# Transformer block: forgetting and stick-breaking attention, then product-key expert feed-forward

A Trainium2 kernel in raw Bass, and a series of changes to it. Each change is traced through the code, then its result is given.

Weight units stream through two `raw` slots: the sync engine loads them, the scalar engine's `split_hi` and gpsimd's `split_lo` divide each into a high and a low part, and the tensor engine multiplies the parts in `gemm` or `chunk_unit`. The counts `raw_loaded`, `hi_done`, `lo_done` and `unit_done` carry each unit along this chain. After eight forgetting and eight stick-breaking heads, `chunk_unit` applies `w_out` and `score_pe` scores the product keys. Three token blocks then go through all experts densely, with gates built by `gate_batch` in `banks[6]` and `banks[7]`, while the last block fetches only its chosen rows by `gather`, in two row buffers counted by `gathered` and `gather_used`. All order between engines comes from explicit semaphore waits.

## The inputs

The reference program's inputs, by name, type and shape:

~~~text
x: float32 [1, 512, 2048]
attn_norm_g: float32 [1, 2048]
w_in: float32 [1, 2048, 7176]
b_forget: float32 [1, 8]
q_norm_g: float32 [1, 128]
k_norm_g: float32 [1, 128]
w_out: float32 [1, 2048, 2048]
ffn_norm_g: float32 [1, 2048]
w_peer_q: float32 [1, 2048, 2048]
peer_sub_keys: float32 [1, 8, 2, 128, 128]
peer_u: float32 [1, 16384, 2048]
peer_v: float32 [1, 16384, 2048]
~~~

## The kernel

This version passes the check below. Parts that the changes do not touch are left out, as marked.

~~~python
from contextlib import ExitStack
import concourse.bass as bass
from concourse import mybir
F32 = mybir.dt.float32
F32R = mybir.dt.float32r
BF16 = mybir.dt.bfloat16
U32 = mybir.dt.uint32
ALU = mybir.AluOpType
ACT = mybir.ActivationFunctionType
AX = mybir.AxisListType
P = 128
T = 512
D = 2048
TB = T // P
KC = D // P
HD = 128
NFOX = 8
NSB = 8
HEADS = NFOX + NSB
PH = 8
TOPK = 16
NKEYS = 128
GRP = 4
NGRP = NKEYS // GRP
CH = D // 512
LAG = 9
DB = TB - 1
TD = DB * P
NMAIN = NGRP - LAG
GT = 32
NGC = TD // GT
SLOTS = PH * TOPK
TILES0, TILES = 6, 10
GM = 5
GTAIL = (2, 1)
G_TAIL0 = GM * NMAIN
EPS = 1e-6
SCALE = float(HD) ** -0.5
LOWEST = -3.0e38
MASKED = -1.0e30
N_FOX = 1
N_SB = N_FOX + 4 * NFOX
N_OUT = N_SB + 3 * NSB
N_PQ = N_OUT + CH * (HEADS // 4)
N_PRO = N_PQ + 2 * PH
N_MAIN = N_PRO + GRP * LAG
N_TAIL = N_MAIN + 2 * GRP * NMAIN
N_END = N_TAIL + GRP * LAG
assert TILES0 + DB * TILES == GRP * LAG
assert G_TAIL0 + (LAG // 2) * sum(GTAIL) + 1 == SLOTS
M_PQ = N_OUT
M_PRO = M_PQ + 2 * PH
M_MAIN = M_PRO + GRP * LAG
TOPK_STEPS = 21
FOX_OFF = [P * i * (i + 1) // 2 for i in range(TB + 1)]
COL_OFF = [0]
for _j in range(TB):
    COL_OFF.append(COL_OFF[-1] + P * (TB - _j))
TRI = FOX_OFF[TB]
def build(nc, x, attn_g, w_in, b_forget, q_g, k_g, w_out, ffn_g, ffn_row, w_pq, sub_keys, u, v, u_rows,
          v_rows, out):
    ctx = ExitStack()
    with ctx:
        def sb(name, shape, dt=F32):
            return ctx.enter_context(nc.sbuf_tensor(name, shape, dt))
        def sem(name):
            return ctx.enter_context(nc.semaphore(name))
        score_dram = nc.dram_tensor("score_scratch", [TB, P, 2 * PH * NKEYS], F32, kind="Internal").ap()
        gate_dram = nc.dram_tensor("gate_scratch", [NGC, P, NKEYS * GT], F32, kind="Internal").ap()
        act_dram = nc.dram_tensor("act_scratch", [NKEYS, P, TD], F32, kind="Internal").ap()
# ... lines 71 to 96 left out
        def at(o, n, parts=P):
            return arena[0:parts, o:o + n]
# ... lines 99 to 144 left out
        banks = [ctx.enter_context(nc.psum_tensor(f"bank{b}", [P, 512], F32)) for b in range(8)]
        gemm_bank = [banks[4], banks[5]]
        CHUNK_BANKS = [[banks[6], banks[7], banks[4], banks[5]], banks[0:4]]
        DENSE_BANKS = [[banks[6], banks[7], banks[3]], banks[0:3]]
# ... lines 149 to 230 left out
        block = ctx.enter_context(nc.Block())
        def load(sp, k, src, i=0, stride=0):
            s = k % 2
            if isinstance(i, int) and k + stride * i < 2:
                pass
            else:
                sp.wait_ge(lo_done, k - 1 + stride * i)
            sp.dma_start(raw[s][:], src).then_inc(raw_loaded[s], 16)
        def split_hi(act, k, i=0, stride=0):
            s = k % 2
            act.wait_ge(raw_loaded[s], 16 * (k // 2 + 1) + 8 * stride * i)
            if not (isinstance(i, int) and k + stride * i < 2):
                act.wait_ge(unit_done, k - 1 + stride * i)
            nc.scalar.activation(wh[s][:], raw[s][:], ACT.Copy).then_inc(hi_done, 1)
        def split_lo(pool, k, i=0, stride=0):
            s = k % 2
            pool.wait_ge(hi_done, k + 1 + stride * i)
            nc.gpsimd.tensor_tensor(wl[s][:], raw[s][:], wh[s][:].bitcast(F32),
                                    ALU.subtract).then_inc(lo_done, 1)
        def gemm(pe, k, m, i=0, stride=0, mstride=0, width=T, between=None):
            s, b = k % 2, m % 2
            w_h = wh[s][:].rearrange("p (c e) -> p c e", e=P)
            w_l = wl[s][:].rearrange("p (c e) -> p c e", e=P)
            pe.wait_ge(lo_done, k + 1 + stride * i)
            if not (isinstance(i, int) and m + mstride * i < 2):
                pe.wait_ge(freed[b], m // 2 + (mstride // 2) * i)
            dst = gemm_bank[b][:, 0:width]
            for c in range(KC):
                nc.tensor.matmul(dst, w_h[:, c], xh[:, c, 0:width], start=(c == 0), stop=False)
                nc.tensor.matmul(dst, w_h[:, c], xl[:, c, 0:width], start=False, stop=False)
                last = nc.tensor.matmul(dst, w_l[:, c], xh[:, c, 0:width], start=False,
                                        stop=(c == KC - 1))
                if c == KC - 1:
                    last.then_inc(unit_done, 1)
                if between is not None and c % 2 == 1:
                    between(c // 2)
        def chunk_unit(pe, k, set_, first, final, a_hi, a_lo, prev, i=0, stride=0):
            s = k % 2
            w_h = wh[s][:].rearrange("p (e n) -> p e n", e=GRP)
            w_l = wl[s][:].rearrange("p (e n) -> p e n", e=GRP)
            pe.wait_ge(lo_done, k + 1 + stride * i)
            for e in range(GRP):
                for tb, bank in enumerate(set_):
                    rows_ = slice(tb * P, tb * P + P)
                    begin = first and e == 0
                    end = final and e == GRP - 1
                    if begin:
                        prev(tb)
                    nc.tensor.matmul(bank[:], a_hi(e)[:, rows_], w_h[:, e], start=begin, stop=False)
                    nc.tensor.matmul(bank[:], a_hi(e)[:, rows_], w_l[:, e], start=False, stop=False)
                    mm = nc.tensor.matmul(bank[:], a_lo(e)[:, rows_], w_h[:, e], start=False, stop=end)
                    if end and tb < len(set_) - 1:
                        mm.then_inc(chunk_done, 1)
            mm.then_inc(unit_done, 1)
        def add_chunk(dve, k, done, c, set_, i=0, stride=0, dstride=0):
            for tb, bank in enumerate(set_):
                if tb < len(set_) - 1:
                    dve.wait_ge(chunk_done, done + tb + 1 + dstride * i)
                else:
                    dve.wait_ge(unit_done, k + 1 + stride * i)
                dst = acc[:, tb, c * 512:(c + 1) * 512] if isinstance(c, int) else \
                    acc[:, tb, bass.ds(c * 512, 512)]
                nc.vector.tensor_tensor(dst, bank[:], dst, ALU.add).then_inc(chunk_out, 1)
# ... lines 294 to 311 left out
        def norm_hi(act, z, tb):
            for a in range(4):
                g = 16 * z + 4 * tb + a
                act.wait_ge(gained, g + 1)
                nc.scalar.activation(xh[:, 4 * a:4 * a + 4, tb * P:(tb + 1) * P],
                                     scaled[g % 2].rearrange("p (c t) -> p c t", c=4),
                                     ACT.Copy).then_inc(xh_done, 1)
# ... lines 319 to 368 left out
        def zero(n):
            return isinstance(n, int) and n <= 0
        def wait_from(eng, s, n):
            if not zero(n):
                eng.wait_ge(s, n)
        def wait_apart(eng, s, n):
# ... lines 375 to 380 left out
            if eng.engine == nc.gpsimd.engine:
                nc.gpsimd.tensor_tensor(own, ones[:, 0:1], ones[:, 0:1], ALU.mult)
            else:
                nc.vector.memset(own, 0.0)
        def evacuated(eng, m, i=0, ms=0):
            eng.wait_ge(freed[m % 2], m // 2 + 1 + (ms // 2) * i)
        def fox_at(buf, i):
            return buf[:, FOX_OFF[i]:FOX_OFF[i + 1]]
        def col_at(buf, j):
            return buf[:, COL_OFF[j]:COL_OFF[j + 1]]
        def mixed_at(h):
            if isinstance(h, int):
                return mixed[:, h * T:(h + 1) * T]
            return mixed[:, bass.ds(h * T, T)]
        @block.sync
        def _(sp):
            for tb in range(TB):
                sp.dma_start(acc[:, tb, :], x[tb * P:(tb + 1) * P, :]).then_inc(x_loaded, 16)
            sp.dma_start(gains[:, 0, :], attn_g).then_inc(const_loaded, 16)
            sp.dma_start(gains[:, 1, :], ffn_g).then_inc(const_loaded, 16)
            sp.dma_start(qk_gain[:, 0:1], q_g).then_inc(const_loaded, 16)
            sp.dma_start(qk_gain[:, 1:2], k_g).then_inc(const_loaded, 16)
            sp.dma_start(bf[:], b_forget).then_inc(const_loaded, 16)
            for n in range(3):
                load(sp, n, w_in[n])
            with sp.Fori(0, (N_OUT - 3) // 2) as i:
                for k in (3, 4):
                    load(sp, k, w_in[i * 2 + k], i, 2)
            load(sp, N_OUT, w_out[0])
            load(sp, N_OUT + 1, w_out[1])
            load(sp, N_OUT + 2, w_out[2])
            load(sp, N_OUT + 3, w_out[3])
            for tb in range(TB):
                sp.wait_ge(mix_lo, tb + 1)
                sp.dma_start(acc[:, tb, :], x[tb * P:(tb + 1) * P, :]).then_inc(x_loaded, 16)
            sp.dma_start(gain_row, ffn_row.partition_broadcast(P)).then_inc(const_loaded, 16)
            with sp.Fori(0, 6) as i:
                for k in (4, 5):
                    load(sp, N_OUT + k, w_out[i * 2 + k], i, 2)
            load(sp, N_PQ, w_pq[0])
            load(sp, N_PQ + 1, w_pq[1])
            sp.wait_ge(xl_done, 32)
            sp.dma_start(keysT, sub_keys).then_inc(keys_loaded, 16)
            def store_scores(j0, i=0):
                j = j0 + 2 * i
                sp.wait_ge(score_out, j + 1)
                sp.dma_start(score_dram_j[j], s_out[j0 % 2].rearrange("p (b n) -> p b n", b=TB)
                             ).then_inc(score_stored[j0 % 2], 16)
            load(sp, N_PQ + 2, w_pq[2])
            with sp.Fori(0, 6) as i:
                for k in (3, 4):
                    load(sp, N_PQ + k, w_pq[i * 2 + k], i, 2)
                    store_scores(k - 3, i)
            load(sp, N_PQ + 15, w_pq[15])
            store_scores(12)
            load(sp, N_PRO, u[0])
            store_scores(13)
            load(sp, N_PRO + 1, u[1])
            store_scores(14)
            store_scores(15)
            def store_h(et, m, slot, i=0, ms=0):
                evacuated(sp, m, i, ms)
                sp.dma_start(act_dram[et], h_out[slot]).then_inc(h_stored[slot], 16)
            for s in range(2):
                sp.wait_ge(score_stored[s], 16 * PH)
            sp.sem_inc(gate_stored, 16)
            for s in range(2):
                sp.sem_inc(h_stored[s], 16)
            sp.sem_inc(gather_used, 2)
            sp.wait_ge(xtok_done, 1)
            sp.dma_start(s_cur, score_dram[TB - 1]).then_inc(cur_loaded, 16)
            for k in range(TILES0):
                load(sp, N_PRO + k + 2, u[k + 2])
                store_h(k, M_PRO + k, k % 2)
            sp.wait_ge(topk_step, TOPK_STEPS)
            sp.dma_start(s_cur, score_dram[0]).then_inc(cur_loaded, 16)
            with sp.Fori(0, DB) as t:
                for j in range(TILES):
                    k = TILES0 + j
                    if j >= TILES - 3:
                        q = j - (TILES - 3)
                        sp.wait_ge(gate_out, t * 32 + 8 * q + 10)
                        sp.dma_start(gate_dram[t * 4 + q], gate_piece).then_inc(gate_stored, 16)
                    load(sp, N_PRO + k + 2, u[t * TILES + (k + 2)], t, TILES)
                    if j == TILES - 4:
                        sp.wait_ge(topk_step, t * TOPK_STEPS + 2 * TOPK_STEPS)
                        sp.dma_start(s_cur, score_dram[t + 1]).then_inc(cur_loaded, 16)
                    store_h(t * TILES + k, M_PRO + k, k % 2, t, TILES)
                sp.wait_ge(gate_out, t * 32 + 34)
                sp.dma_start(gate_dram[t * 4 + 3], gate_piece).then_inc(gate_stored, 16)
            def load_group(g):
                for s in range(2):
                    sp.wait_ge(h_stored[s], g * 32 + 48)
                sp.dma_start(h_grp.rearrange("p (e t) -> p e t", e=GRP), act_groups[g]).then_inc(grp_loaded, 16)
                sp.dma_start(g_grp.rearrange("p (c n) -> p c n", c=NGC), gate_groups[g]).then_inc(grp_loaded, 16)
            sp.wait_ge(gate_stored, 16 * NGC + 16)
            sp.wait_ge(chosen_done, 1 + DB)
            sp.wait_ge(cur_loaded, 16 * (2 + DB))
            load_group(0)
            def main_sp(g, last):
                for k in range(8):
# ... lines 482 to 484 left out
                    elif kk < 8:
                        src = v[g * 4 + (kk - 4)]
                    elif not last:
                        src = u[g * 4 + (GRP * (LAG + 1) + kk - 8)]
                    else:
                        src = v[g * 4 + 4 + (kk - 8)]
                    load(sp, N_MAIN + kk, src, g, 8)
                    if k < 4:
                        store_h(g * 4 + (GRP * LAG + k), M_MAIN + k, k % 2, g, 4)
# ... lines 494 to 499 left out
            def tail_sp(i, r):
                sp.wait_ge(w_lo, i * 8 + 4 * (NMAIN + r + 1))
                load_group(i * 2 + (NMAIN + 1 + r))
                for c in range(CH):
                    load(sp, N_TAIL + 4 * r + c + 2, v[i * 8 + (4 * NMAIN + 4 * r + c + 2)], i, 8)
            with sp.Fori(0, LAG // 2) as i:
                tail_sp(i, 0)
# ... lines 507 to 518 left out
        def _(pool):
# ... lines 520 to 554 left out
            def gather(table, idx, j, q, i=0, qs=0):
                wait_apart(pool, gather_used, q + 1 + qs * i)
                nc.gpsimd.indirect_dma_start(
                    out=rows_g[q % 2], out_offset=None, in_=table,
                    in_offset=bass.IndirectOffsetOnAxis(ap=idx[:, j:j + 1], axis=0)
                ).then_inc(gathered[q % 2], 16)
            def group_gathers(ns, q0, grp, i=0, qs=0, gs=0):
                def issue(j):
                    if j == 0:
                        wait_apart(pool, idx_u_ready, grp + 1 + gs * i)
                    if j == ns:
                        wait_apart(pool, idx_v_ready, grp + 1 + gs * i)
                    gather(u_rows if j < ns else v_rows, idx_u if j < ns else idx_v, j % ns, q0 + j, i, qs)
                return issue
            pool.wait_ge(gate_stored, 16 * NGC + 16)
            first = group_gathers(GM, 0, 0)
            first(0)
            def main_pool(g, nxt):
                mine = group_gathers(GM, 0, 0, g, 2 * GM, 1)
                for k in range(8):
                    split_lo(pool, N_MAIN + k + 1, g, 8)
                    for j in ((1,), (2,), (3, 4), (5,), (6,), (7, 8), (9,), ())[k]:
                        mine(j)
                nxt(0)
            with pool.Fori(0, NMAIN - 1) as g:
                main_pool(g, group_gathers(GM, 2 * GM, 1, g, 2 * GM, 1))
            main_pool(NMAIN - 1, group_gathers(GTAIL[0], 2 * G_TAIL0, NMAIN))
            def tail_pool(i, nxt):
                q0 = 2 * G_TAIL0
                even = group_gathers(GTAIL[0], q0, NMAIN, i, 6, 2)
                odd = group_gathers(GTAIL[1], q0 + 4, NMAIN + 1, i, 6, 2)
                for c in range(CH):
                    split_lo(pool, N_TAIL + c + 1, i, 8)
                    if c < CH - 1:
# ... lines 589 to 595 left out
            def even_start(i, n):
                return group_gathers(GTAIL[0], 2 * G_TAIL0 + 6 * n, NMAIN + 2 * n, i, 6, 2)
# ... lines 598 to 600 left out
            tail_pool(LAG // 2 - 1, final)
            split_lo(pool, N_END - 3)
            final(1)
            split_lo(pool, N_END - 2)
            split_lo(pool, N_END - 1)
        @block.scalar
        def _(act):
# ... lines 608 to 612 left out
            def forget_act():
                evacuated(act, 0)
                nc.scalar.activation(ftmp, flog, ACT.Abs).then_inc(act_step, 1)
                act.wait_ge(act_step, 1)
                nc.scalar.activation(ftmp, ftmp, ACT.Exp, scale=-1.0).then_inc(act_step, 1)
                act.wait_ge(act_step, 2)
                nc.scalar.activation(ftmp, ftmp, ACT.Ln, bias=ones[0:PH, 0:1]).then_inc(act_step, 1)
            def gate_act(p):
                act.wait_ge(unit_done, p * 4 + 5)
                wait_from(act, mixed_done, p)
                nc.scalar.activation(gT, gemm_bank[0][:], ACT.Exp, scale=-1.0).then_inc(freed[0], 1)
            def exp_act(p):
                wait_from(act, pt_done, p * 4)
                for i in range(TB):
                    act.wait_ge(nmax_done, p * 4 + i + 1)
                    nc.scalar.activation(fox_at(prob, i), banks[i][:, 0:(i + 1) * P], ACT.Exp,
                                         bias=fox_stat[:, i:i + 1],
                                         accum_out=fox_stat[:, 4 + i:5 + i]).then_inc(exp_done, 1)
            def square_act(h, c):
                act.wait_ge(freed[(1 + c) % 2], h * 2 + (1 + c) // 2 + 1)
                wait_from(act, qk_normed, h * 2)
                nc.scalar.activation([q_sq, k_sq][c], [q_raw, k_raw][c], ACT.Square).then_inc(sq_done, 1)
            def value_act(k, i=0, stride=0):
                act.wait_ge(unit_done, k + 1 + stride * i)
                nc.scalar.activation(vT, gemm_bank[k % 2][:], ACT.Copy).then_inc(freed[k % 2], 1)
            def rms_act(h):
                for c, buf in enumerate((q_sq, k_sq)):
                    act.wait_ge(ss_done, h * 2 + c + 1)
                    nc.scalar.activation(buf, banks[c][:], ACT.Sqrt, bias=eps[:, 0:1],
                                         scale=1.0 / HD).then_inc(rms_done, 1)
# ... lines 643 to 661 left out
            def query_act(k, i=0):
                act.wait_ge(unit_done, k + 1 + 6 * i)
                nc.scalar.activation(qn, gemm_bank[k % 2][:], ACT.Copy, scale=SCALE).then_inc(freed[k % 2], 1)
# ... lines 665 to 673 left out
            def weight_act(s):
                for j in range(TB):
                    act.wait_ge(tri_done, s * 4 + j + 1)
                    nc.scalar.activation(col_at(probT, j), banks[j][:, 0:(TB - j) * P],
                                         ACT.Exp).then_inc(at_done, 1)
# ... lines 679 to 701 left out
            softplus_act(NSB - 1)
            act.wait_ge(unit_done, N_OUT)
            def mix_split(k):
                act.wait_ge(mixed_done, 4 * k + 4)
                nc.scalar.activation(xh[:, 4 * k:4 * k + 4, :].rearrange("p a b -> p (a b)"),
                                     mixed[:, k * D:(k + 1) * D], ACT.Copy).then_inc(mix_hi, 1)
# ... lines 708 to 716 left out
            def query_out(k, m, i=0):
                act.wait_ge(unit_done, k + 1 + 2 * i)
                nc.scalar.activation(qp[(m - M_PQ) % 2], gemm_bank[m % 2][:],
                                     ACT.Copy).then_inc(freed[m % 2], 1)
            def query_slot(j, i, first):
                if not first:
                    act.wait_ge(score_done, 2 * i + j - 1)
                query_out(N_PQ + j, M_PQ + j, i)
# ... lines 725 to 733 left out
            def gelu_act(k, m, slot, et, i=0, ks=0, ets=0):
                act.wait_ge(unit_done, k + 1 + ks * i)
                act.wait_ge(h_stored[slot], 16 + 8 * (et - slot) + 8 * ets * i)
                nc.scalar.activation(h_out[slot], gemm_bank[m % 2][:, 0:TD], ACT.Gelu).then_inc(freed[m % 2], 1)
            def weight_exp(n):
                act.wait_ge(diff_done, n)
                nc.scalar.activation(weight, weight, ACT.Exp).then_inc(gexp_done, 1)
# ... lines 741 to 745 left out
            with act.Fori(0, DB) as t:
                for j in range(TILES):
                    k = TILES0 + j
                    gelu_act(N_PRO + k - 1, M_PRO + k - 1, (k - 1) % 2, k - 1, t, TILES, TILES)
                    split_hi(act, N_PRO + k + 1, t, TILES)
                    if j == TILES - 5:
                        weight_exp(t + 2)
                    if j >= TILES - 4:
                        q = j - (TILES - 4)
                        act.wait_ge(gate_stored, t * 64 + 16 * (q + 1))
                        for b in range(8 * q, 8 * q + 8):
# ... lines 757 to 760 left out
                                ACT.Copy).then_inc(gate_out, 1)
            et = GRP * LAG - 1
            gelu_act(N_MAIN - 1, M_MAIN - 1, et % 2, et)
            def dots_gelu(ns, q, i=0, qs=0):
                act.wait_ge(gather_used, 2 + q + qs * i)
                nc.scalar.activation(dots[:, 0:ns], dots[:, 0:ns], ACT.Gelu).then_inc(dots_act, 1)
            def main_act(g):
                for k in range(8):
                    if 1 <= k <= 4:
                        gelu_act(N_MAIN + k - 1, M_MAIN + k - 1, (GRP * LAG + k - 1) % 2, GRP * LAG + k - 1,
                                 g, 8, 4)
                    split_hi(act, N_MAIN + k + 1, g, 8)
                    for j in range(2 * k, 2 * k + 2) if k < 2 else ():
                        act.wait_ge(w_gated, g * 4 + j + 1)
                        if j == 0:
                            act.wait_ge(unit_done, g * 8 + N_MAIN)
                        nc.scalar.activation(gh[:, j * TD:(j + 1) * TD], h_grp[:, j * TD:(j + 1) * TD],
                                             ACT.Copy).then_inc(w_hi, 1)
                    if k == 4:
                        dots_gelu(GM, GM, g, 2 * GM)
            with act.Fori(0, NMAIN) as g:
                main_act(g)
            def tail_w_act(i, r, first=False):
                if not first:
                    act.wait_ge(unit_done, i * 8 + (N_TAIL + 4 * (r - 1)))
                for j in range(GRP):
                    act.wait_ge(w_gated, i * 8 + (NMAIN + r) * 4 + j + 1)
                    nc.scalar.activation(xh[:, 4 * (r % 2) + j, 0:TD], h_grp[:, j * TD:(j + 1) * TD],
                                         ACT.Copy).then_inc(w_hi, 1)
            act.wait_ge(unit_done, N_TAIL - 4)
            tail_w_act(0, 0, True)
            with act.Fori(0, LAG // 2) as i:
                for r in range(2):
                    for c in range(CH):
                        split_hi(act, N_TAIL + 4 * r + c + 1, i, 8)
                        if c == 0:
                            tail_w_act(i, r + 1)
                        if c == 2:
                            dots_gelu(GTAIL[r], 2 * G_TAIL0 + (5 if r else 2), i, 6)
            for n in range(N_END - 3, N_END):
                split_hi(act, n)
                if n == N_END - 2:
                    dots_gelu(1, 2 * SLOTS - 1)
        @block.vector
        def _(dve):
            dve.wait_ge(const_ready, 1)
            dve.wait_ge(const_loaded, 16 * 5)
            dve.wait_ge(x_loaded, 16 * TB)
            nc.vector.tensor_scalar(qk_gain[:, 2:3], qk_gain[:, 0:1], SCALE, None, ALU.mult)
            norm_dve(dve, 0)
            def copy_out(k, dst, i=0, stride=0):
                dve.wait_ge(unit_done, k + 1 + stride * i)
                nc.vector.tensor_copy(dst, gemm_bank[k % 2][:]).then_inc(freed[k % 2], 1)
            def max_dve(p):
                for i in range(TB):
                    dve.wait_ge(logits_done, p * 4 + i + 1)
                    nc.vector.tensor_reduce(fox_stat[:, i:i + 1], banks[i][:, 0:(i + 1) * P], AX.X, ALU.max,
                                            negate=True).then_inc(nmax_done, 1)
            def prob_dve(p):
# ... lines 820 to 823 left out
                for i in range(TB):
                    dve.wait_ge(rsum_inv, p * 4 + i + 1)
                    nc.vector.tensor_scalar(fox_at(prob, i), fox_at(prob, i), fox_stat[:, 8 + i:9 + i],
                                            None, ALU.mult).then_inc(prob_done, 1)
            def vtok_dve(a):
                dve.wait_ge(vt_done, a + 1)
                nc.vector.tensor_copy(vtok, banks[7][:]).then_inc(vtok_done, 1)
            def turned_dve(p):
                for j in range(TB):
                    dve.wait_ge(pt_done, p * 4 + j + 1)
                    nc.vector.tensor_copy(col_at(probT, j), banks[j][:, 0:(TB - j) * P]).then_inc(pt_out, 1)
            def gate_dve(p):
                dve.wait_ge(freed[0], p * 2 + 3)
                nc.vector.tensor_scalar(gT, gT, 1.0, None, ALU.add).then_inc(gate_step, 1)
                dve.wait_ge(gate_step, p * 2 + 1)
                nc.vector.reciprocal(gT, gT).then_inc(gate_step, 1)
                dve.wait_ge(gate_step, p * 2 + 2)
                dve.wait_ge(o_done, p + 1)
                nc.vector.tensor_tensor(mixed_at(p), banks[6][:], gT, ALU.mult).then_inc(mixed_done, 1)
            def decay_dve(h):
                wait_from(dve, logits_done, h * 4)
                pick = sel[:, h:h + 1] if isinstance(h, int) else sel[:, bass.ds(h, 1)]
                nc.vector.tensor_scalar(cl[0:PH], csum, pick, None, ALU.mult)
                nc.vector.tensor_scalar(cr[32:32 + PH], csum, pick, None, ALU.mult).then_inc(c_ready, 1)
            def rms_dve(h):
                for c, buf in enumerate((q_sq, k_sq)):
# ... lines 850 to 894 left out
            def mixed_dve(s):
                dve.wait_ge(o_done, s + (NFOX + 1))
                nc.vector.tensor_copy(mixed_at(s + NFOX), banks[6][:]).then_inc(mixed_done, 1)
# ... lines 898 to 918 left out
            def mix_rest(k):
                dve.wait_ge(mix_hi, k + 1)
                nc.vector.tensor_tensor(xl[:, 4 * k:4 * k + 4, :].rearrange("p a b -> p (a b)"),
                                        mixed[:, k * D:(k + 1) * D],
                                        xh[:, 4 * k:4 * k + 4, :].rearrange("p a b -> p (a b)").bitcast(F32),
                                        ALU.subtract).then_inc(mix_lo, 1)
# ... lines 925 to 940 left out
            def score_out_dve(j, i=0):
                dve.wait_ge(score_done, i * 2 + j + 1)
                if not isinstance(i, int):
                    dve.wait_ge(score_stored[j], i * 16)
                nc.vector.tensor_copy(s_out[j], banks[j][:]).then_inc(score_out, 1)
            score_out_dve(0)
            score_out_dve(1)
            with dve.Fori(1, PH) as i:
                score_out_dve(0, i)
                score_out_dve(1, i)
            def choice_dve(nth, t=None):
                count = [0]
                def step(ins):
                    count[0] += 1
                    ins.then_inc(topk_step, 1)
                    wait_apart(dve, topk_step, nth * TOPK_STEPS + count[0])
                halves = [(h, c) for h in range(PH) for c in range(2)]
                def s_of(h, c):
                    return s_cur[:, (2 * h + c) * NKEYS:(2 * h + c + 1) * NKEYS]
                wait_apart(dve, cur_loaded, nth * 16 + 16)
                for r in range(2):
                    e = slice(8 * r, 8 * r + 8)
# ... lines 963 to 1043 left out
            def gate_mult(g):
                dve.wait_ge(grp_loaded, g * 32 + 32)
                for j in range(GRP):
                    mine = h_grp[:, j * TD:(j + 1) * TD].rearrange("p (c t) -> p c t", c=NGC)
                    nc.vector.tensor_tensor(
                        mine, mine, g_grp.rearrange("p (c e t) -> p c e t", c=NGC, e=GRP)[:, :, j, :],
                        ALU.mult).then_inc(w_gated, 1)
            def gate_rest(g, hi_of, lo_of):
                for j in range(GRP):
                    dve.wait_ge(w_hi, g * 4 + j + 1)
                    nc.vector.tensor_tensor(lo_of(j), h_grp[:, j * TD:(j + 1) * TD], hi_of(j).bitcast(F32),
                                            ALU.subtract).then_inc(w_lo, 1)
            def slots_of(buf, s0, ns, i, ss):
                s = i * ss + s0
                return buf[:, s:s + ns] if isinstance(s, int) else buf[:, bass.ds(s, ns)]
            def set_idx(idx, ready, s0, ns, i=0, ss=0):
                nc.vector.tensor_copy(idx[:, 0:ns], slots_of(g_idx, s0, ns, i, ss)).then_inc(ready, 1)
            def dot(j, q, i=0, qs=0):
                dve.wait_ge(gathered[q % 2], 16 * (q // 2 + 1) + 8 * qs * i)
                nc.vector.tensor_tensor_reduce(out=rows_g[q % 2], in0=rows_g[q % 2], in1=x_tok, scale=1.0,
                                               scalar=0.0, op0=ALU.mult, op1=ALU.add,
                                               accum_out=dots[:, j:j + 1]).then_inc(gather_used, 1)
            def coefs(s0, ns, n, i=0, ss=0, gs=0):
                dve.wait_ge(dots_act, n + 1 + gs * i)
                nc.vector.tensor_tensor(dots[:, GM:GM + ns], dots[:, 0:ns], slots_of(g_wt, s0, ns, i, ss),
                                        ALU.mult).then_inc(coef_done, 1)
                dve.wait_ge(coef_done, n + 1 + gs * i)
            def add_row(j, q, i=0, qs=0):
                dve.wait_ge(gathered[q % 2], 16 * (q // 2 + 1) + 8 * qs * i)
                dve.wait_ge(gather_used, q + 2 + qs * i)
                nc.vector.scalar_tensor_tensor(out=acc[:, DB, :], in0=rows_g[q % 2],
                                               scalar=dots[:, GM + j:GM + j + 1], in1=acc[:, DB, :],
                                               op0=ALU.mult, op1=ALU.add).then_inc(gather_used, 1)
# ... lines 1077 to 1079 left out
            def tail_mult(i, r):
                gate_mult(i * 2 + (NMAIN + r))
            def tail_rest(i, r):
                b = 4 * (r % 2)
                gate_rest(i * 2 + (NMAIN + r), lambda j: xh[:, b + j, 0:TD], lambda j: xl[:, b + j, 0:TD])
            def main_dve(g, last):
                def d(j):
                    dot(j, j, g, 2 * GM)
                def r(j):
                    add_row(j, GM + j, g, 2 * GM)
                def chunk(c):
                    add_chunk(dve, N_MAIN + GRP + c, 12 + 2 * c, c, DENSE_BANKS[c % 2], g, 8, 8)
                set_idx(idx_v, idx_v_ready, 0, GM, g, GM)
                gate_mult(g)
                d(0)
                gate_rest(g, lambda j: gh[:, j * TD:(j + 1) * TD], lambda j: gl[:, j * TD:(j + 1) * TD])
                for j in range(1, GM):
                    d(j)
                if last:
                    set_idx(idx_u, idx_u_ready, G_TAIL0, GTAIL[0])
                else:
                    set_idx(idx_u, idx_u_ready, GM, GM, g, GM)
                coefs(0, GM, 0, g, GM, 1)
                r(0)
                for c in range(CH):
                    if last and c == 2:
                        tail_mult(0, 0)
                    chunk(c)
                    if last and c == 2:
                        tail_rest(0, 0)
                    r(c + 1)
            with dve.Fori(0, NMAIN - 1) as g:
                main_dve(g, False)
            main_dve(NMAIN - 1, True)
            def tail_dve(i, r, next_ns):
                ns, s0 = GTAIL[r], G_TAIL0 + r * GTAIL[0]
                q0 = 2 * s0
                set_idx(idx_v, idx_v_ready, s0, ns, i, 3)
                tail_mult(i, r + 1)
                dot(0, q0, i, 6)
                tail_rest(i, r + 1)
                if ns > 1:
                    dot(1, q0 + 1, i, 6)
                set_idx(idx_u, idx_u_ready, s0 + ns, next_ns, i, 3)
                for c in range(CH):
                    if c == 2:
                        coefs(s0, ns, NMAIN + r, i, 3, 2)
                    if 2 <= c < ns + 2:
                        add_row(c - 2, q0 + ns + c - 2, i, 6)
                    add_chunk(dve, N_TAIL + 4 * r + c, 12 + 8 * (NMAIN + r) + 2 * c, c, DENSE_BANKS[c % 2], i,
                              8, 16)
            with dve.Fori(0, LAG // 2 - 1) as i:
# ... lines 1132 to 1134 left out
            tail_dve(LAG // 2 - 1, 1, 1)
            s0, q0 = SLOTS - 1, 2 * SLOTS - 2
            set_idx(idx_v, idx_v_ready, s0, 1)
            dot(0, q0)
            for c in range(CH):
                if c == 2:
                    coefs(s0, 1, NGRP - 1)
                    add_row(0, q0 + 1)
                add_chunk(dve, N_END - CH + c, 12 + 8 * (NGRP - 1) + 2 * c, c, DENSE_BANKS[c % 2])
        @block.tensor
        def _(pe):
            pe.wait_ge(const_ready, 1)
            norm_pe(pe, 0)
            pe.wait_ge(xl_done, 16)
            gemm(pe, 0, 0)
            def sumsq_pe(h):
                for c, buf in enumerate((q_sq, k_sq)):
                    pe.wait_ge(sq_done, h * 2 + c + 1)
                    if c == 0:
                        wait_from(pe, pt_out, h * 4)
                    nc.tensor.matmul(banks[c][:], ones[:], buf, start=True, stop=True).then_inc(ss_done, 1)
# ... lines 1156 to 1166 left out
            def vturn_pe(a, k, i=0, stride=0):
                evacuated(pe, k, i, stride)
                wait_from(pe, vtok_done, a)
                for j in range(TB):
                    mm = nc.tensor.transpose(banks[7][:, j * P:(j + 1) * P], vT[:, j * P:(j + 1) * P], ident[:])
                mm.then_inc(vt_done, 1)
# ... lines 1173 to 1225 left out
            def stick_pair_pe(i, peeled):
                for r in range(2):
                    k = N_SB + 3 * r
                    s = i * 2 + r
                    if peeled and r == 0:
                        logits_pe(NFOX - 1)
                        gemm(pe, k, k)
                        vturn_pe(NFOX - 1, 3, NFOX - 1, 4)
                        pturn_pe(NFOX - 1)
                        gemm(pe, k + 1, k + 1)
                        out_pe(NFOX - 1, pt_out, 4 * NFOX)
                        gemm(pe, k + 2, k + 2)
                    else:
                        z_pe(s - 1, k - 3, i)
                        gemm(pe, k, k, i, 6, 6)
                        vturn_pe(s + (NFOX - 1), k - 1, i, 6)
                        tri_pe(s - 1)
                        gemm(pe, k + 1, k + 1, i, 6, 6)
                        out_pe(s + (NFOX - 1), at_done, s * 4)
                        gemm(pe, k + 2, k + 2, i, 6, 6)
            stick_pair_pe(0, True)
            with pe.Fori(1, NSB // 2) as i:
                stick_pair_pe(i, False)
            z_pe(NSB - 1, N_OUT - 3)
            vturn_pe(HEADS - 1, N_OUT - 1)
            tri_pe(NSB - 1)
            out_pe(HEADS - 1, at_done, 4 * NSB)
            with pe.Fori(0, 2) as w:
                for r in range(2):
                    for q in range(4):
                        pe.wait_ge(mix_lo, q + 1)
                        chunk_unit(pe, N_OUT + 4 * r + q, CHUNK_BANKS[r], q == 0, q == 3,
                                   lambda e: xh[:, 4 * q + e, :], lambda e: xl[:, 4 * q + e, :],
                                   lambda tb: pe.wait_ge(chunk_out, w * 8 + 4 * r + tb + 1), w, 8)
            norm_pe(pe, 1)
            pe.wait_ge(xl_done, 32)
            def score_pe(j, i=0):
                evacuated(pe, M_PQ + j, i, 2)
                wait_from(pe, score_out, i * 2 + (j - 1))
                b = j % 2
                for tb in range(TB):
                    n = i * 2 + j
                    mm = nc.tensor.matmul(banks[b][:, tb * P:(tb + 1) * P], qp[b][:, tb * P:(tb + 1) * P],
                                          keysT[:, n, :], start=True, stop=True)
                mm.then_inc(score_done, 1)
            gemm(pe, N_PQ, M_PQ)
            gemm(pe, N_PQ + 1, M_PQ + 1)
            pe.wait_ge(keys_loaded, 16)
            for j in range(2):
                score_pe(j)
                gemm(pe, N_PQ + 2 + j, M_PQ + 2 + j)
            with pe.Fori(1, PH - 1) as i:
                for j in range(2):
                    score_pe(j, i)
                    gemm(pe, N_PQ + 2 + j, M_PQ + 2 + j, i, 2, 2)
            score_pe(0, PH - 1)
            score_pe(1, PH - 1)
            for k in range(TILES0):
                gemm(pe, N_PRO + k, M_PRO + k, width=TD)
            def gate_batch(t, b):
                pe.wait_ge(hot_done, t * 32 + b + 1)
                pe.wait_ge(gate_out, t * 32 + b + 1)
                for n in range(4):
                    mm = nc.tensor.matmul(banks[6 + b % 2][:, n * P:(n + 1) * P],
                                          gh[:, (b % 2) * 512 + n * P:(b % 2) * 512 + (n + 1) * P].bitcast(F32),
                                          hot_gate[b % 2][:, n * P:(n + 1) * P], start=True, stop=True)
                mm.then_inc(gate_done, 1)
            with pe.Fori(0, DB) as t:
                for j in range(TILES):
                    q = j - (TILES - 4)
                    if q == 0:
                        pe.wait_ge(slots_done, t + 1)
                        for a in range(3):
                            mm = nc.tensor.transpose(banks[0][:, a * P:(a + 1) * P], slots[:, a, :], ident[:])
                        mm.then_inc(slots_turned, 1)
                    def between(part):
                        for b in ((), (), (0,), (1,), (2,), (3,), (4, 5), (6, 7))[part]:
                            gate_batch(t, 8 * q + b)
                    gemm(pe, N_PRO + TILES0 + j, M_PRO + TILES0 + j, t, TILES, TILES, TD,
                         between if q >= 0 else None)
            pe.wait_ge(gate_out, DB * 32 + 2)
            def v_chunk(k, d, c, a_hi, a_lo, i, stride, dstride):
                chunk_unit(pe, k, DENSE_BANKS[c % 2], True, True, a_hi, a_lo,
                           lambda tb: pe.wait_ge(chunk_out, 19 + 3 * d + tb + 3 * dstride * i), i, stride)
            with pe.Fori(0, NMAIN) as g:
                for k in range(GRP):
                    gemm(pe, N_MAIN + k, M_MAIN + k, g, 8, 4, TD)
                pe.wait_ge(w_lo, g * 4 + 4)
                for c in range(CH):
                    v_chunk(N_MAIN + GRP + c, c, c, lambda e: gh[:, e * TD:(e + 1) * TD],
                            lambda e: gl[:, e * TD:(e + 1) * TD], g, 8, 4)
            def tail_pe(i, r):
                pe.wait_ge(w_lo, i * 8 + 4 * (NMAIN + r + 1))
                w = 4 * (r % 2)
                for c in range(CH):
                    v_chunk(N_TAIL + 4 * r + c, 4 * (NMAIN + r) + c, c, lambda e: xh[:, w + e, 0:TD],
                            lambda e: xl[:, w + e, 0:TD], i, 8, 8)
            with pe.Fori(0, LAG // 2) as i:
                tail_pe(i, 0)
                tail_pe(i, 1)
            tail_pe(LAG // 2, 0)
_INS = ["x", "attn_g", "w_in", "b_forget", "q_g", "k_g", "w_out", "ffn_g", "ffn_row", "w_pq",
        "sub_keys", "u", "v", "u_rows", "v_rows"]
def kernel(x, attn_norm_g, w_in, b_forget, q_norm_g, k_norm_g, w_out, ffn_norm_g, w_peer_q,
# ... lines 1330 to 1333 left out
    def arr(a):
        return np.asarray(a)
    def units(w):
        return np.ascontiguousarray(w.reshape(KC, P, -1, P).transpose(2, 1, 0, 3)).reshape(-1, P, D)
# ... lines 1338 to 1366 left out
    for name in _INS:
        a = np.ascontiguousarray(data[name])
        arrays[f"in_{name}"] = a
        args.append(nc.dram_tensor(f"in_{name}", a.shape, mybir.dt.from_np(a.dtype), kind="ExternalInput").ap())
    args.append(nc.dram_tensor("out_y", (T, D), F32, kind="ExternalOutput").ap())
# ... lines 1372 to 1376 left out
~~~

## The check

Each version is built for the chip and then run in the instruction-level simulator with its race detector on. The run must end, and the outputs must be finite and agree with the reference within bounds. A version can fail by a data race (a PSUM bank conflict among them), a semaphore race, a deadlock, NaN or inf, wrong values, a read of memory that it has not written, or a refusal by the build. The simulator fills memory that was never written with NaN and refuses most reads of bytes that still belong to an earlier tile.

## Change 1, to the kernel above

~~~diff
--- before.py
+++ after.py
@@ -462,10 +462,9 @@
                         sp.wait_ge(gate_out, t * 32 + 8 * q + 10)
                         sp.dma_start(gate_dram[t * 4 + q], gate_piece).then_inc(gate_stored, 16)
                     load(sp, N_PRO + k + 2, u[t * TILES + (k + 2)], t, TILES)
-                    if j == TILES - 4:
-                        sp.wait_ge(topk_step, t * TOPK_STEPS + 2 * TOPK_STEPS)
-                        sp.dma_start(s_cur, score_dram[t + 1]).then_inc(cur_loaded, 16)
                     store_h(t * TILES + k, M_PRO + k, k % 2, t, TILES)
+                sp.wait_ge(topk_step, t * TOPK_STEPS + 2 * TOPK_STEPS)
+                sp.dma_start(s_cur, score_dram[t + 1]).then_inc(cur_loaded, 16)
                 sp.wait_ge(gate_out, t * 32 + 34)
                 sp.dma_start(gate_dram[t * 4 + 3], gate_piece).then_inc(gate_stored, 16)
             def load_group(g):
~~~

The change moves the wait on `topk_step` and the reload of `s_cur` from the tile `j == TILES - 4` to after the ten tiles, ahead of the last `gate_piece` store. Two things are to be checked: whether `topk_step` can reach its count without anything the sync engine issues only after that wait, and whether every engine waiting for `cur_loaded` leaves the ten tiles able to finish first.

`choice_dve` number `nth` waits for `cur_loaded` at `nth * 16 + 16` and posts 21 steps. The moved wait, `t * TOPK_STEPS + 2 * TOPK_STEPS`, asks for choices 0 to t + 1. Choice t + 1 needs `cur_loaded` at 32 + 16t: two loads stand before the loop and each earlier trip adds one. Its `weight_exp(t + 2)` stands at tile 5 on the scalar engine, fed by loads that the ten tiles issue. So the count is reachable, and `s_cur` is still overwritten only after choice t + 1.

The delayed load serves choice t + 2, where there is one, and the sync engine's own wait for 80 after the loop, which five loads meet. Meanwhile `store_h` of tile 9 needs a `gelu_act` behind the trip's 32 gate copies. Those need `gate_stored` up to 64t + 64, which is 16 to start, 64t, and the three stores inside the tiles. They need hot fills too, and these cannot be queued behind choice t + 2: its `weight_exp(t + 3)` is issued a trip later, behind the same copies. The tiles finish on choice t + 1, and the load follows.

Verdict: it passes the check.

Result: the version passed the check.

## Change 2, to the kernel above

~~~diff
--- before.py
+++ after.py
@@ -1115,8 +1115,8 @@
                 ns, s0 = GTAIL[r], G_TAIL0 + r * GTAIL[0]
                 q0 = 2 * s0
                 set_idx(idx_v, idx_v_ready, s0, ns, i, 3)
+                dot(0, q0, i, 6)
                 tail_mult(i, r + 1)
-                dot(0, q0, i, 6)
                 tail_rest(i, r + 1)
                 if ns > 1:
                     dot(1, q0 + 1, i, 6)
@@ -1261,7 +1261,8 @@
             pe.wait_ge(xl_done, 32)
             def score_pe(j, i=0):
                 evacuated(pe, M_PQ + j, i, 2)
-                wait_from(pe, score_out, i * 2 + (j - 1))
+                if not isinstance(i, int):
+                    pe.wait_ge(score_out, i * 2 + (j - 1))
                 b = j % 2
                 for tb in range(TB):
                     n = i * 2 + j
~~~

The change puts the first `dot` of `tail_dve` ahead of `tail_mult`, and makes `score_pe` wait on `score_out` only when `i` is a loop variable. Two things are to be checked: whether `gathered` can reach the count of that `dot` before `tail_mult` has run, and whether every `score_pe` call with an integer `i` writes its bank only after `score_out_dve` has copied the previous scores out.

In the first tail pass `q0` is 230. Its gather is the `nxt(0)` of the last `main_pool` and waits for `gather_used` at 231, two starting credits plus uses 0 to 228, and for `idx_u_ready`. The vector engine posts those uses, and the last `idx_u_ready`, by the end of `main_dve`. `tail_mult` posts only `w_gated`, which that gather does not await, so the moved `dot` gets its rows.

Integer calls of `score_pe` are `i` 0 and `PH - 1`. At 0 the counts were -1 and 0, which `wait_from` skips anyway. `score_pe(0, PH - 1)` writes score 14 into `banks[0]` over score 12, and its count was 13, the copy of score 12. Now only `evacuated` is left, `freed[1]` at 36, posted by the scalar engine.

The last vector count behind the tensor engine is 12, from `score_pe(1, i)` at trip 6, which covers copies 0 to 11. The load chain of its `gemm` adds no more, since unit `N_PQ + 15` follows `store_scores` of 11. Copy 12 may still be reading `banks[0]`. The Trainium skill's page on PSUM says two engines on one bank and quadrant at once collide and corrupt data. `score_pe(1, PH - 1)` has the same gap on `banks[1]`, one call later.

Verdict: it fails with a data race.

Result: the version failed with a data race.

~~~text
PsumBankConflict: PSUM bank conflict (core 0): PE WRITE(bank0) and the earlier DVE READ(bank0) both use PSUM bank 0, partitions 0-31, and nothing orders them: the earlier instruction is DVE instruction #433 and engine PE is only synchronized with DVE instructions through #432. Two engines may not access one 2048-byte PSUM bank within the same 32-partition quadrant at the same time, reads included and whether or not their bytes overlap (here partitions 0-127 on DVE and 0-127 on PE): the bank is one single-ported RAM per partition and the hardware does not arbitrate. On trn2 the NEFF runs to completion and NRT reports TRAINIUM_NC_ERROR_TYPE_PSUM_COLLISION (NRT_EXEC_COMPLETED_WITH_ERR, code 1004), a colliding read can return corrupted data and a colliding Activation or DVE write is mostly dropped; measured for every pairing of a PE write, an Activation read or write and a DVE read or write in one block, clean across quadrants and across banks. Order the two with a semaphore wait, or put them on different banks. (neuron-cc's scheduler fences such pairs, in a pass concourse does not run; Tile serializes the accesses to each PSUM bank.)
[cut]
~~~

## Change 3, on top of change 1

This one passes the check and is taken as given; a later change starts from it.

~~~diff
--- before.py
+++ after.py
@@ -262,8 +262,8 @@
                                         stop=(c == KC - 1))
                 if c == KC - 1:
                     last.then_inc(unit_done, 1)
-                if between is not None and c % 2 == 1:
-                    between(c // 2)
+                if between is not None and c % 4 == 3:
+                    between(c // 4)
         def chunk_unit(pe, k, set_, first, final, a_hi, a_lo, prev, i=0, stride=0):
             s = k % 2
             w_h = wh[s][:].rearrange("p (e n) -> p e n", e=GRP)
@@ -408,14 +408,12 @@
                     load(sp, k, w_in[i * 2 + k], i, 2)
             load(sp, N_OUT, w_out[0])
             load(sp, N_OUT + 1, w_out[1])
-            load(sp, N_OUT + 2, w_out[2])
-            load(sp, N_OUT + 3, w_out[3])
             for tb in range(TB):
                 sp.wait_ge(mix_lo, tb + 1)
                 sp.dma_start(acc[:, tb, :], x[tb * P:(tb + 1) * P, :]).then_inc(x_loaded, 16)
             sp.dma_start(gain_row, ffn_row.partition_broadcast(P)).then_inc(const_loaded, 16)
-            with sp.Fori(0, 6) as i:
-                for k in (4, 5):
+            with sp.Fori(0, 7) as i:
+                for k in (2, 3):
                     load(sp, N_OUT + k, w_out[i * 2 + k], i, 2)
             load(sp, N_PQ, w_pq[0])
             load(sp, N_PQ + 1, w_pq[1])
@@ -426,17 +424,13 @@
                 sp.wait_ge(score_out, j + 1)
                 sp.dma_start(score_dram_j[j], s_out[j0 % 2].rearrange("p (b n) -> p b n", b=TB)
                              ).then_inc(score_stored[j0 % 2], 16)
-            load(sp, N_PQ + 2, w_pq[2])
-            with sp.Fori(0, 6) as i:
-                for k in (3, 4):
+            with sp.Fori(0, 7) as i:
+                for k in (2, 3):
                     load(sp, N_PQ + k, w_pq[i * 2 + k], i, 2)
-                    store_scores(k - 3, i)
-            load(sp, N_PQ + 15, w_pq[15])
-            store_scores(12)
+                    store_scores(k - 2, i)
             load(sp, N_PRO, u[0])
-            store_scores(13)
+            store_scores(14)
             load(sp, N_PRO + 1, u[1])
-            store_scores(14)
             store_scores(15)
             def store_h(et, m, slot, i=0, ms=0):
                 evacuated(sp, m, i, ms)
@@ -572,7 +566,7 @@
                 mine = group_gathers(GM, 0, 0, g, 2 * GM, 1)
                 for k in range(8):
                     split_lo(pool, N_MAIN + k + 1, g, 8)
-                    for j in ((1,), (2,), (3, 4), (5,), (6,), (7, 8), (9,), ())[k]:
+                    for j in [(1, 2), (3,), (4,), (5,), (6,), (7,), (8,), (9,)][k]:
                         mine(j)
                 nxt(0)
             with pool.Fori(0, NMAIN - 1) as g:
@@ -1114,8 +1108,8 @@
                 ns, s0 = GTAIL[r], G_TAIL0 + r * GTAIL[0]
                 q0 = 2 * s0
                 set_idx(idx_v, idx_v_ready, s0, ns, i, 3)
+                dot(0, q0, i, 6)
                 tail_mult(i, r + 1)
-                dot(0, q0, i, 6)
                 tail_rest(i, r + 1)
                 if ns > 1:
                     dot(1, q0 + 1, i, 6)
@@ -1260,7 +1254,8 @@
             pe.wait_ge(xl_done, 32)
             def score_pe(j, i=0):
                 evacuated(pe, M_PQ + j, i, 2)
-                wait_from(pe, score_out, i * 2 + (j - 1))
+                if not isinstance(i, int):
+                    pe.wait_ge(score_out, i * 2 + (j - 1))
                 b = j % 2
                 for tb in range(TB):
                     n = i * 2 + j
@@ -1268,17 +1263,14 @@
                                           keysT[:, n, :], start=True, stop=True)
                 mm.then_inc(score_done, 1)
             gemm(pe, N_PQ, M_PQ)
+            pe.wait_ge(keys_loaded, 16)
+            score_pe(0)
             gemm(pe, N_PQ + 1, M_PQ + 1)
-            pe.wait_ge(keys_loaded, 16)
-            for j in range(2):
-                score_pe(j)
-                gemm(pe, N_PQ + 2 + j, M_PQ + 2 + j)
-            with pe.Fori(1, PH - 1) as i:
+            score_pe(1)
+            with pe.Fori(1, PH) as i:
                 for j in range(2):
+                    gemm(pe, N_PQ + j, M_PQ + j, i, 2, 2)
                     score_pe(j, i)
-                    gemm(pe, N_PQ + 2 + j, M_PQ + 2 + j, i, 2, 2)
-            score_pe(0, PH - 1)
-            score_pe(1, PH - 1)
             for k in range(TILES0):
                 gemm(pe, N_PRO + k, M_PRO + k, width=TD)
             def gate_batch(t, b):
@@ -1298,7 +1290,7 @@
                             mm = nc.tensor.transpose(banks[0][:, a * P:(a + 1) * P], slots[:, a, :], ident[:])
                         mm.then_inc(slots_turned, 1)
                     def between(part):
-                        for b in ((), (), (0,), (1,), (2,), (3,), (4, 5), (6, 7))[part]:
+                        for b in ((), (0, 1), (2, 3, 4), (5, 6, 7))[part]:
                             gate_batch(t, 8 * q + b)
                     gemm(pe, N_PRO + TILES0 + j, M_PRO + TILES0 + j, t, TILES, TILES, TD,
                          between if q >= 0 else None)
~~~

## Change 4, on top of change 3

~~~diff
--- before.py
+++ after.py
@@ -763,11 +763,11 @@
                         gelu_act(N_MAIN + k - 1, M_MAIN + k - 1, (GRP * LAG + k - 1) % 2, GRP * LAG + k - 1,
                                  g, 8, 4)
                     split_hi(act, N_MAIN + k + 1, g, 8)
-                    for j in range(2 * k, 2 * k + 2) if k < 2 else ():
-                        act.wait_ge(w_gated, g * 4 + j + 1)
-                        if j == 0:
+                    if k < 4:
+                        act.wait_ge(w_gated, g * 4 + k + 1)
+                        if k == 0:
                             act.wait_ge(unit_done, g * 8 + N_MAIN)
-                        nc.scalar.activation(gh[:, j * TD:(j + 1) * TD], h_grp[:, j * TD:(j + 1) * TD],
+                        nc.scalar.activation(gh[:, k * TD:(k + 1) * TD], h_grp[:, k * TD:(k + 1) * TD],
                                              ACT.Copy).then_inc(w_hi, 1)
                     if k == 4:
                         dots_gelu(GM, GM, g, 2 * GM)
@@ -788,11 +788,11 @@
                         split_hi(act, N_TAIL + 4 * r + c + 1, i, 8)
                         if c == 0:
                             tail_w_act(i, r + 1)
-                        if c == 2:
+                        if c == 1:
                             dots_gelu(GTAIL[r], 2 * G_TAIL0 + (5 if r else 2), i, 6)
             for n in range(N_END - 3, N_END):
                 split_hi(act, n)
-                if n == N_END - 2:
+                if n == N_END - 3:
                     dots_gelu(1, 2 * SLOTS - 1)
         @block.vector
         def _(dve):
~~~

The change spreads the four `gh` copies of `main_act` over four steps, one each, and issues the tail's `dots_gelu` calls one step earlier. Two things are to be checked: whether `w_hi` can reach `gate_rest`'s counts without a `split_lo` queued behind a gather that waits for a later `dot`, and whether each earlier `dots_gelu` waits only for `gather_used` increments that need no later `split_hi`.

Copy `k` of `gh` now follows `split_hi(act, N_MAIN + k + 1, g, 8)`, so the fourth `w_hi` stands behind the split of unit +4. That split needs unit +2 finished, and its load needs unit +2 split: `split_lo` up to `N_MAIN + 2`. Of the group's gathers in this pass only 1 and 2 are queued before that, and gather 2 needs `d(0)`, issued before `gate_rest`. Gather 3 needs `d(1)` and comes after it. `w_hi` reaches every count.

For `r` 1 the one `dot` is issued before `tail_mult`, which `tail_w_act(i, r + 1)` has awaited at `c == 0`. For `r` 0 the second `dot` follows `tail_rest`, fed by that same `tail_w_act`. Its gather awaits only earlier passes' uses, and is the first of the three that `even` still has for the three steps of `if c < CH - 1:`.

The last call awaits 257, two credits plus 255 uses, ending with `dot(0, q0)` at 254. Its gather stands ahead of `split_lo(pool, N_END - 3)`, and the `add_chunk` calls before it need units up to `N_END - 5`. No later `split_hi` is involved.

Verdict: it passes the check.

Result: the version passed the check.

## Change 5, to the kernel above

~~~diff
--- before.py
+++ after.py
@@ -408,8 +408,6 @@
                     load(sp, k, w_in[i * 2 + k], i, 2)
             load(sp, N_OUT, w_out[0])
             load(sp, N_OUT + 1, w_out[1])
-            load(sp, N_OUT + 2, w_out[2])
-            load(sp, N_OUT + 3, w_out[3])
             for tb in range(TB):
                 sp.wait_ge(mix_lo, tb + 1)
                 sp.dma_start(acc[:, tb, :], x[tb * P:(tb + 1) * P, :]).then_inc(x_loaded, 16)
~~~

The change removes the sync engine's loads of `w_out[2]` and `w_out[3]` and leaves the loop that starts at `w_out[4]` as it was. Two things are to be checked: whether each of the sixteen `w_out` units that `chunk_unit` consumes is still loaded into `raw`, and whether `lo_done` can reach the count for which the loop's first `load` waits.

`chunk_unit` consumes sixteen units, `N_OUT` to `N_OUT + 15`, which are 57 to 72. The remaining loads bring `w_out[0]` and `w_out[1]` as 57 and 58, and the loop brings `w_out[4]` to `w_out[15]` as 61 to 72. Units 59 and 60 are never loaded, so only fourteen of sixteen have a load.

Odd units use slot 1. Units 1, 3, up to 57 are 29 loads, so `raw_loaded[1]` stands at 464. `split_hi` of unit 59 waits for `16 * (k // 2 + 1)`, which is 480. `split_lo` of 59 waits for `hi_done` at 60, so `lo_done` stops at 59, one for each of units 0 to 58. The loop's first `load`, unit 61, has a loop variable as `i` and therefore waits for `lo_done` at `k - 1`, which is 60.

That load is also the next one into `raw[1]`. The sync engine waits for gpsimd's `lo_done`, gpsimd for the scalar engine's `hi_done`, and the scalar engine for a `raw_loaded[1]` that only the sync engine's held load could raise. The tensor engine waits for the same `lo_done` of 60 in `chunk_unit`.

Verdict: it deadlocks.

Result: the version deadlocked.

~~~text
DeadlockException: Deadlock detected!
simulate(): machine quiescent with 41 timeline(s) still parked — deadlock:
  core 0 I-1641: parked on SemWait { wait: SyncWait { sync_type: semaphore, id: 105, ant_name: Some("raw_loaded1"), wait_mode: sem_ge_reg, wait_value: None, wait_reg: Some("Activation_tmp_1630") }, receive_overhead_ns: 4 }
  core 0 I-6031: parked on DeviceAcquire { device: Engine { engine: PE, component: WAIT_STAGE }, role: OTHER, parts: DeviceParts { mask: 65535, mode: 0 } }
  core 0 I-6031: parked on SemWait { wait: SyncWait { sync_type: semaphore, id: 107, ant_name: Some("lo_done"), wait_mode: sem_ge_reg, wait_value: None, wait_reg: Some("PE_tmp_6028") }, receive_overhead_ns: 29 }
[cut]
~~~

## Change 6, to the kernel above

~~~diff
--- before.py
+++ after.py
@@ -414,8 +414,8 @@
                 sp.wait_ge(mix_lo, tb + 1)
                 sp.dma_start(acc[:, tb, :], x[tb * P:(tb + 1) * P, :]).then_inc(x_loaded, 16)
             sp.dma_start(gain_row, ffn_row.partition_broadcast(P)).then_inc(const_loaded, 16)
-            with sp.Fori(0, 6) as i:
-                for k in (4, 5):
+            with sp.Fori(0, 7) as i:
+                for k in (2, 3):
                     load(sp, N_OUT + k, w_out[i * 2 + k], i, 2)
             load(sp, N_PQ, w_pq[0])
             load(sp, N_PQ + 1, w_pq[1])
~~~

The change makes the sync engine's `w_out` loop run seven times from unit 2 instead of six times from unit 4, and keeps the separate loads of `w_out[2]` and `w_out[3]`. Two things are to be checked: whether each `raw_loaded` count that `split_hi` awaits stands for the unit it then reads, and whether each `load` writes `raw[s]` only after its previous contents have been split.

`N_OUT` is 57, and units 57 to 60 are loaded before the loop. `raw[1]` has then received units 1, 3, up to 59: 30 loads, 480, which is what `split_hi` of unit 59 awaits. The loop's first trip loads 59 and 60 again and raises `raw_loaded[1]` to 496. `split_hi` of unit 61 awaits `16 * (61 // 2 + 1)`, also 496, so that count stands for a repeat of unit 59. The counts are off from unit 61 on.

The one wait in `load` is `sp.wait_ge(lo_done, k - 1 + stride * i)`. For the loop's first load `k` is 59, so it asks for 58, which covers units 0 to 57. But `raw[1]` already holds unit 59, and neither its `split_hi` nor its `split_lo` is part of that count. The `mix_lo` waits before the loop count `mix_rest`, not splits.

So the repeated write of `raw[1]` is unordered with the scalar engine's read of unit 59: a data race, met before any count of unit 61 matters. This write repeats the bytes of `w_out[2]`; on a chip the harm would come from the shifted counts.

Verdict: it fails with a data race.

Result: the version failed with a data race.

~~~text
RaceCondition: Single-core race (core 0)
WRITE(raw1) without proper synchronization with prior op READ(raw1) which is Activation instruction #267, but this WRITE is only synchronized with Activation instructions through #266. The current op is SDMA packets on HWDGE queue of SP (qSPDynamicHW) engines 0,1,2,3,4,5,6,7,8,9,10,11,12,13,14,15 (#75 on engine 0).
Prior Instruction I-1647 : ACT Activation wait:S[unit_done]>=R[Activation_tmp_1644] out=[dt.float32r@wh1_set:[[2048, 128], [1, 2048]]] in=[dt.float32@raw1_set:[[2048, 128], [1, 2048]], 0, 1, 0] func=ActivationFunctionType.Copy  update:S[hi_done]++1
[cut]
~~~
